# A change to a kernel

A Trainium2 kernel in Tile for eight cores. Each change is traced through the code before it is run; then its result is given, and at the end why.

## The inputs

From the reference program:

~~~python
D_MODEL = 1024
BATCH = 1
SEQ = 256
DEPTH = 2
MIX_WIDTH = D_MODEL
DN_HEAD_DIM = 128
DN_WIDTH = D_MODEL // 2
DN_HEADS = DN_WIDTH // DN_HEAD_DIM
SB_HEAD_DIM = 64
SB_WIDTH = MIX_WIDTH - DN_WIDTH
SB_HEADS = SB_WIDTH // SB_HEAD_DIM
CONV_K = 4
CHUNK = 64
SB_BLOCK = 128
D_FF = 2816
N_EXPERTS = 8
TOP_K = 2
D_FF_EXPERT = 3584
N_DENSE = (DEPTH + 1) // 2
N_MOE = DEPTH // 2
EPS = 1e-6
IN_SPLITS = (DN_WIDTH, DN_WIDTH, DN_WIDTH, DN_WIDTH, DN_HEADS, DN_HEADS, SB_WIDTH, SB_WIDTH, SB_WIDTH)
P_IN = sum(IN_SPLITS)
kernel_name = "hybrid_deltanet_stickbreaking_moe"
_drawn_inputs = setup_float32
def setup_float32(seed: int = 0) -> dict:
    key = jax.random.key(0)
    ks = jax.random.split(key, 19)
    def normal(k, shape, scale):
        return jax.random.normal(k, shape, jnp.float32) * scale
    def gain(k, shape):
        return 1.0 + 0.05 * jax.random.normal(k, shape, jnp.float32)
    x = normal(ks[0], (BATCH, SEQ, D_MODEL), 1.0)
    norm_mix_pre = gain(ks[1], (DEPTH, D_MODEL))
    norm_mix_post = gain(ks[2], (DEPTH, D_MODEL))
    norm_ffn_pre = gain(ks[3], (DEPTH, D_MODEL))
    norm_ffn_post = gain(ks[4], (DEPTH, D_MODEL))
    w_in = normal(ks[5], (DEPTH, D_MODEL, P_IN), D_MODEL ** -0.5)
    conv_w = normal(ks[6], (DEPTH, CONV_K, 3 * DN_WIDTH), CONV_K ** -0.5)
    dn_a_log = jnp.log(jax.random.uniform(ks[7], (DEPTH, DN_HEADS), jnp.float32, 1.0, 16.0))
    dt = jnp.exp(jax.random.uniform(ks[8], (DEPTH, DN_HEADS), jnp.float32, math.log(1e-3), math.log(1e-1)))
    dn_dt_bias = dt + jnp.log(-jnp.expm1(-dt))
    dn_norm_w = gain(ks[9], (DEPTH, DN_HEAD_DIM))
    sb_norm_w = gain(ks[10], (DEPTH, SB_HEAD_DIM))
    w_out = normal(ks[11], (DEPTH, MIX_WIDTH, D_MODEL), MIX_WIDTH ** -0.5)
    ffn_w_gate = normal(ks[12], (N_DENSE, D_MODEL, D_FF), D_MODEL ** -0.5)
    ffn_w_up = normal(ks[13], (N_DENSE, D_MODEL, D_FF), D_MODEL ** -0.5)
    ffn_w_down = normal(ks[14], (N_DENSE, D_FF, D_MODEL), D_FF ** -0.5)
    router_w = normal(ks[15], (N_MOE, D_MODEL, N_EXPERTS), D_MODEL ** -0.5)
    moe_w_gate = normal(ks[16], (N_MOE, N_EXPERTS, D_MODEL, D_FF_EXPERT), D_MODEL ** -0.5)
    moe_w_up = normal(ks[17], (N_MOE, N_EXPERTS, D_MODEL, D_FF_EXPERT), D_MODEL ** -0.5)
    moe_w_down = normal(ks[18], (N_MOE, N_EXPERTS, D_FF_EXPERT, D_MODEL), D_FF_EXPERT ** -0.5)
    return {"x": x, "norm_mix_pre": norm_mix_pre, "norm_mix_post": norm_mix_post,
            "norm_ffn_pre": norm_ffn_pre, "norm_ffn_post": norm_ffn_post, "w_in": w_in,
            "conv_w": conv_w, "dn_a_log": dn_a_log, "dn_dt_bias": dn_dt_bias, "dn_norm_w": dn_norm_w,
            "sb_norm_w": sb_norm_w, "w_out": w_out, "ffn_w_gate": ffn_w_gate, "ffn_w_up": ffn_w_up,
            "ffn_w_down": ffn_w_down, "router_w": router_w, "moe_w_gate": moe_w_gate,
            "moe_w_up": moe_w_up, "moe_w_down": moe_w_down}
def setup_float32(seed=0):
    import zlib
    import numpy as np
    out = dict(_drawn_inputs(seed))
    spreads = {}
    factors = {}
    for name, (base, spread) in spreads.items():
        noise = np.random.default_rng([zlib.crc32(name.encode()), seed]).standard_normal(out[name].shape)
        drawn = base * np.exp(spread * noise) if base else spread * noise
        out[name] = __import__('jax').numpy.asarray(drawn.astype(out[name].dtype))
    for name, factor in factors.items():
        out[name] = (out[name] * factor).astype(out[name].dtype)
    return out
def setup_inputs():
    return {k: jnp.asarray(v).astype(jnp.bfloat16) for k, v in setup_float32(0).items()}
~~~

## The kernel

This version passes the check below. Parts that the changes do not touch are left out, as marked.

~~~python
import math
from concourse import mybir
import concourse.bass as bass
from concourse.kernels.custom_comms.mesh import tile_mesh_einops_device
A = mybir.AluOpType
F = mybir.ActivationFunctionType
BF = mybir.dt.bfloat16
HF = mybir.dt.float16
FP = mybir.dt.float32
I32 = mybir.dt.int32
SYNC = mybir.DependencyInfo(mybir.DependencyClass.Sync, mybir.DependencyReason.DATA)
MESH = ("core_a", "core_b", "hbm")
GROUPS = [list(range(8))]
T = 256
D = 1024
NEG = -30000.0
EPS = 1e-6
FF = 3584
HSCALE = 1.0 / 16.0
def input_shard_spec():
    return {
        "ffn_w_gate": (None, None, MESH),
        "ffn_w_up": (None, None, MESH),
        "ffn_w_down": (None, MESH, None),
        "moe_w_gate": (None, MESH, None, None),
        "moe_w_up": (None, MESH, None, None),
        "moe_w_down": (None, MESH, None, None),
    }
class Kernel:
    def __init__(self, tc, ins, outs):
        self.tc, self.nc, self.ins, self.out = tc, tc.nc, ins, outs[0]
        self.uid = 0
    def nm(self, base):
        self.uid += 1
        return f"{base}_{self.uid}"
    TAGS = {"xn": "A4", "part": "A4", "hc": "A4", "xs": "B4", "rr": "B4", "hr": "C4", "junkx": "D4", "junky": "send", "xo": "recv"}
    def sb(self, tag, shape, dt, pool=None):
        return (pool or self.mix).tile(shape, dt, name=self.nm(tag), tag=self.TAGS.get(tag, tag) if pool is None else tag)
    def ps(self, shape=(128, 512), dt=FP):
        return self.psum.tile(list(shape), dt, name=self.nm("ps"), tag="ps")
    def mm(self, out, lhsT, rhs, start, stop):
        return self.nc.tensor.matmul(out, lhsT, rhs, start=start, stop=stop)
    def warm(self, n, rhs):
        k, cols = rhs.partition_size(), rhs.free_size()
        for _ in range(n):
            self.mm(self.scr[:, 0:cols], self.ident16[0:k], rhs, True, True)
    def act(self, out, in_, func, **kw):
        return self.nc.scalar.activation(out=out, in_=in_, func=func, **kw)
    def tt(self, out, a, b, op, eng=None):
        return (eng or self.nc.vector).tensor_tensor(out=out, in0=a, in1=b, op=op)
    def ts(self, out, a, s1, s2, op0, op1=None, eng=None):
        kw = dict(out=out, in0=a, scalar1=s1, scalar2=s2, op0=op0)
        if op1 is not None:
            kw["op1"] = op1
        return (eng or self.nc.vector).tensor_scalar(**kw)
    def stt(self, out, a, s, b, op0, op1):
        return self.nc.vector.scalar_tensor_tensor(out=out, in0=a, scalar=s, in1=b, op0=op0, op1=op1)
    def cp(self, out, in_, eng=None):
        return (eng or self.nc.vector).tensor_copy(out=out, in_=in_)
    def a2a(self, out, in_):
        tile_mesh_einops_device(self.tc, out, in_, rearrange="R p S f -> S p R f", replica_groups=GROUPS)
    def ag(self, out, in_):
        tile_mesh_einops_device(self.tc, out, in_, repeat="R p f -> S p R f", replica_groups=GROUPS)
    def queue_moe(self):
        wg, wu, wd = (self.ins[k][0, 0] for k in ("moe_w_gate", "moe_w_up", "moe_w_down"))
        q = []
        half = FF // 2
        for h in range(2):
            for k in range(8):
                for dst, src in ((self.mg, wg), (self.mu, wu)):
                    t = dst[k][h]
                    if t is not None:
                        q.append((lambda t=t: t[:], src[k * 128:(k + 1) * 128, h * half:(h + 1) * half]))
        self.pref = [x for x in q if x[0] is not None]
    def queue_late(self, pool):
        wu, wd = (self.ins[k][0, 0] for k in ("moe_w_up", "moe_w_down"))
        half = FF // 2
        for k in self.late_up:
            self.mu[k][1] = pool.tile([128, half], BF, name=f"mu{k}_1")
            self.pref.append((lambda t=self.mu[k][1]: t[:], wu[k * 128:(k + 1) * 128, half:]))
        self.md = [pool.tile([128, 1024], BF, name=f"md{k}") for k in range(28)]
        for k in range(28):
            self.pref.append((lambda t=self.md[k]: t[:], wd[k * 128:(k + 1) * 128, :]))
    def prefetch(self, n, anchor=None):
        for _ in range(min(n, len(self.pref))):
            dst, src = self.pref.pop(0)
            i = self.nc.sync.dma_start(out=dst(), in_=src)
            if anchor is not None:
                self.tc.add_manual_dep(i.ins, anchor.ins.name, SYNC, reason="prefetch pacing")
    def load_win(self, l):
        nc, big = self.nc, self.big
        w = big.tile([128, 8, 578], BF, name=f"win{l}", tag="win")
        src = self.ins["w_in"][l].rearrange("(k p) n -> p k n", p=128)
# ... lines 94 to 106 left out
    def load_wout(self, l, anchor=None):
        w = self.big.tile([128, 8, 1024], BF, name=f"wout{l}", tag="wout")
        src = self.ins["w_out"][l]
        for o in (0, 64):
            d = self.nc.sync.dma_start(out=w[o:o + 64], in_=src[8 * o:8 * o + 512, :].rearrange("(r p) n -> p r n", p=64))
            if anchor is not None:
                self.tc.add_manual_dep(d.ins, anchor.ins.name, SYNC, reason="prefetch pacing")
        return w
    def constants(self):
        nc, c = self.nc, self.const
        g = nc.gpsimd
        def t(name, n, dt):
            return c.tile([128, n], dt, name=name, tag=name)
        self.ones = t("ones", 128, BF)
# ... lines 121 to 127 left out
        def sel(out, in_, cmp, fill, step=1, base=0, cm=-1, pat=None):
            g.affine_select(out=out, in_=in_, pattern=pat or [[step, 128]], compare_op=cmp, fill=fill, base=base,
                            channel_multiplier=cm)
        self.identf = t("identf", 128, FP)
        sel(self.identf[:], onef[:], A.is_equal, 0.0)
        self.ident = t("ident", 128, BF)
# ... lines 134 to 140 left out
        self.tri = t("tri", 128, FP)
        sel(self.tri[:], self.blk[:], A.is_ge, 0.0)
        negb = t("negb", 128, FP)
        self.ts(negb[:], self.blk[:], 1.0, 1e30, A.subtract, A.mult)
        self.mI = t("mI", 128, FP)
        sel(self.mI[:], negb[:], A.is_ge, -1e30)
        self.sneg = t("sneg", 128, BF)
        sel(self.sneg[:], zerof[:], A.is_gt, NEG)
        self.spos = t("spos", 128, BF)
        sel(self.spos[:], zerof[:], A.is_gt, -NEG)
        self.revtri = t("revtri", 128, BF)
# ... lines 152 to 168 left out
    def params(self):
        nc, ins = self.nc, self.ins
        prn = self.const.tile([64, 128], BF, name="prn", tag="prn")
# ... lines 172 to 174 left out
        ad = self.const.tile([128, 2, 8], BF, name="ad", tag="ad")
# ... lines 176 to 178 left out
        self.prm = self.const.tile([128, 96], FP, name="prmT", tag="prmT")
# ... lines 180 to 182 left out
    def params2(self):
        nc, ins = self.nc, self.ins
        prm = self.const.tile([128, 128], BF, name="prm", tag="prm")
# ... lines 186 to 195 left out
    def params3(self, prm):
# ... lines 197 to 200 left out
        self.ad = self.const.tile([128, 2, 2], FP, name="adc", tag="adc")
# ... lines 202 to 204 left out
        self.negA = self.const.tile([128, 2], FP, name="negA", tag="negA")
# ... lines 206 to 208 left out
    def make_diag(self, l, eng):
        dq = self.const.tile([128, 4, 128], BF, name=f"dq{l}", tag=f"dq{l}")
        dk = self.const.tile([128, 4, 128], BF, name=f"dk{l}", tag=f"dk{l}")
        dv = self.const.tile([64, 4, 64], BF, name=f"dv{l}", tag=f"dv{l}")
        r = 4 * l
        for t, n, o in ((dk, 128, 72), (dq, 128, 64), (dv, 64, 80)):
            for j in range(4):
                self.ts(t[:, j, :], self.ident[0:n, 0:n], self.prm[0:n, o + r + j:o + r + j + 1], None, A.mult, eng=eng)
        return dq, dk, dv
    def rsqrt(self, out, in_, scale=1.0, post=None):
        t = self.sb("rsq%d" % in_.free_size(), [128, in_.free_size()], FP)
        n = in_.partition_size()
        self.act(t[0:n], in_, F.Ln, bias=self.eps[0:n, 0:1], scale=scale)
        return self.act(out, t[0:n], F.Exp, scale=-0.5)
    def colnorm(self, y):
        sq = self.sb("nsq", [128, 8, 32], BF)
        self.act(sq[:], y, F.Square)
        p = self.ps()
        for c in range(8):
            self.mm(p[:, 0:32], self.ones[:], sq[:, c, :], c == 0, c == 7)
        if self.scr is not None:
            self.warm(5, sq[:].rearrange("p c t -> p (c t)"))
        r = self.sb("nr", [128, 32], FP)
        self.rsqrt(r[:], p[:, 0:32], scale=1.0 / D)
        return r
    def wvec(self, row):
        return self.prm[:, row:row + 8].unsqueeze(2).to_broadcast([128, 8, 32])
    def residual(self, y, l, row):
        r = self.colnorm(y)
        yw = self.sb("yw", [128, 8, 32], FP)
        self.tt(yw[:], y, self.wvec(row + 8 * l), A.mult)
        self.tt(yw[:], yw[:], r[:].unsqueeze(1).to_broadcast([128, 8, 32]), A.mult)
        self.tt(self.x[:], self.x[:], yw[:], A.add)
    def prenorm(self, l, row, pool=None):
        r = self.colnorm(self.x[:])
        xw = self.sb("xw", [128, 8, 32], FP)
        self.tt(xw[:], self.x[:], self.wvec(row + 8 * l), A.mult)
        h = self.sb("hs", [128, 8, 32], HF, pool)
        self.tt(h[:], xw[:], r[:].unsqueeze(1).to_broadcast([128, 8, 32]), A.mult)
        return h
    def gather_h(self, h):
        hr = self.sb("hr", [128, 8, 8, 32], HF)
        self.warm(10, h[:].rearrange("p c t -> p (c t)"))
        self.ag(hr[:].rearrange("p r c t -> p r (c t)"), h[:].rearrange("p c t -> p (c t)"))
        return (lambda c: hr[:, :, c, :]), hr
    def relayout(self, hr, pool=None):
        hc = self.sb("hc", [128, 8, 8, 32], HF, pool)
        v = hr[:].rearrange("p r c t -> p c r t")
        self.cp(hc[:, 0:5], v[:, 0:5])
        self.act(hc[:, 5:8], v[:, 5:8], F.Copy)
        return hc[:].rearrange("p c r t -> p c (r t)")
    def mixer(self, *a):
        E = mybir.EngineType
        with self.tc.manual_schedule(engines={E.PE, E.DVE}):
            return self.mixer_body(*a)
    def mixer_body(self, l, w, hmov, hstat, loads):
        nc, mm = self.nc, self.mm
        V, S, G = nc.vector, nc.scalar, nc.gpsimd
        dq, dk, dv = self.diag[l]
        def bc2(m):
            return m[:].unsqueeze(1).to_broadcast([128, 2, 128])
        def v2(ap):
            return ap.rearrange("p (b n) -> p b n", b=2)
        def tok(ap):
            return ap.rearrange("p (s t) -> p s t", s=8)
        def proj(out, off):
            for c in range(8):
                last = mm(out, w[:, c, off:off + 128], hmov(c), c == 0, c == 7)
            return last
        send = self.sb("send", [128, 8, 2, 32], FP)
        G.memset(send[64:128, :, 1, :], 0.0)
        cq = self.sb("cq", [128, 2, 260], HF)
        G.memset(cq[:, :, 0:4], 0.0)
        cv = self.sb("cv", [64, 260], HF)
# ... lines 283 to 289 left out
        sqT = self.sb("sqT", [64, 256], HF)
# ... lines 291 to 293 left out
        nskT = self.sb("nskT", [64, 256], HF)
# ... lines 295 to 307 left out
        pz = self.ps()
# ... lines 309 to 316 left out
        gM = self.sb("gM", [128, 2, 128], FP)
# ... lines 318 to 320 left out
        za = self.sb("za", [128, 384], FP)
        self.act(za[:], pz[:, 0:384], F.Abs)
        self.act(za[:], za[:], F.Exp, scale=-1.0)
        pq = self.ps()
        proj(pq[:, 0:256], 0)
        pg = self.ps()
        for b in range(2):
            mm(pg[:, 128 * b:128 * b + 128], gM[:, b, :], self.tri[:], True, True)
        pgn = self.ps()
        mm(pgn[:, 0:2], self.tri[:], gg[:, 0:2], True, True)
        mm(pgn[:, 2:4], self.blk[:], gg[:, 0:2], True, True)
        self.act(za[:], za[:], F.Ln, bias=1.0)
        beta = self.sb("beta", [128, 2], FP)
        self.act(beta[:], gg[:, 2:4], F.Exp)
        self.cp(cq[:, 0, 4:260], pq[:, 0:256])
        dm_ = self.sb("dmI", [128, 256], FP)
        self.tt(v2(dm_[:]), v2(pg[:, 0:256]), bc2(self.mI), A.add)
        ngc = self.sb("ngc", [128, 2], FP)
        self.ts(ngc[:], pgn[:, 0:2], -1.0, None, A.mult)
        eB = self.sb("eB", [128, 256], FP)
        self.act(eB[:], pg[:, 0:256], F.Exp)
        Di = self.sb("Di", [128, 256], FP)
        for b in range(2):
            sl = slice(128 * b, 128 * b + 128)
            last6 = self.act(Di[:, sl], dm_[:, sl], F.Exp, bias=ngc[:, b:b + 1])
        S.preload_act_table_set("silu_and_others")
        pc = self.ps()
        for i, dm in ((1, dk), (0, dq)):
            for j in range(4):
                mm(pc[:, 256 * i:256 * i + 256], dm[:, j, :], cq[:, i, 1 + j:257 + j], j == 0, j == 3)
        s = self.sb("sps", [128, 384], HF)
        self.stt(s[:], pz[:, 0:384], 0.0, za[:], A.max, A.add)
# ... lines 353 to 365 left out
        pcn = self.ps()
        for b in range(2):
            for j in range(4):
                mm(pcn[:, 128 * b:128 * b + 128], cq[:, 1, 1 + j + 128 * b:129 + j + 128 * b], dk[:, j, :], j == 0, j == 3)
        pr = self.ps()
        mm(pr[:, 0:256], self.revtri[:], s[:, 0:256], True, False)
        mm(pr[:, 128:256], self.ones[:], s[:, 256:384], False, False)
        mm(pr[:, 0:256], nskT[:, 0:128], sqT[:], False, False)
        mm(pr[:, 0:128], self.ident[:], self.spos[:], False, True)
        mm(pr[:, 256:384], self.revtri[:], s[:, 256:384], True, False)
        mm(pr[:, 256:384], nskT[:, 128:256], sqT[:, 128:256], False, False)
        mm(pr[:, 256:384], self.ident[:], self.spos[:], False, True)
        for b in range(2):
            for j in range(4):
                mm(pcn[:, 256 + 64 * b:320 + 64 * b], cv[:, 1 + j + 128 * b:129 + j + 128 * b], dv[:, j, :], j == 0, j == 3)
        ks = self.sb("ks", [128, 256], HF)
        siluk = self.act(ks[:], pc[:, 256:512], F.Silu)
        self.prefetch(loads[1], siluk)
        qs = self.sb("qs", [128, 256], HF)
        self.act(qs[:], pc[:, 0:256], F.Silu)
        kvn = self.sb("kvn", [128, 384], FP)
        self.act(kvn[:], pcn[:, 0:384], F.Silu)
        zs = self.sb("zs", [64, 256], FP)
        self.act(zs[:], pvz[64:128, 0:256], F.Silu)
        S.preload_act_table_set("natural_log_exp_and_others")
        sqk = self.sb("sqk", [128, 256], BF)
        self.tt(sqk[:], ks[:], ks[:], A.mult)
        sqq = self.sb("sqq", [128, 256], BF)
        self.tt(sqq[:], qs[:], qs[:], A.mult, eng=G)
        pss = self.ps()
        for b in range(2):
            mm(pss[:, b:b + 1], sqk[:, 128 * b:128 * b + 128], self.ones[:, 0:1], True, True)
        pG = self.ps()
        for b in range(2):
            sl = slice(128 * b, 128 * b + 128)
            mm(pG[:, sl], ks[:, sl], ks[:, sl], True, True)
        bk = self.sb("bk", [128, 2], FP)
        self.ts(bk[:], pss[:, 0:2], EPS, None, A.add)
        V.reciprocal(out=bk[:], in_=bk[:])
        self.tt(bk[:], bk[:], beta[:], A.mult)
# ... lines 406 to 419 left out
        P = self.sb("P1", [128, 2, 128], HF)
        self.tt(P[:], Nd[:], bc2(self.ident16), A.add, eng=G)
        W = self.sb("W", [128, 384], HF)
        self.act(W[:], pr[:, 0:384], F.Exp, scale=-1.0)
        evs = [lambda o, i: self.act(o, i, F.Copy), self.cp]
        def level(n, parts, evac):
            out = self.sb(f"lv{n}", [128, 2, parts[0]], HF)
            for b in range(2):
                p = self.ps()
                parts[1](b, p)
                evac[b](out[:, b], p[:, 0:parts[0]])
            return out
        def lv1(b, p):
            mm(p[:, 0:128], Md[:, b], Nd[:, b], True, True)
            mm(p[:, 128:256], Nd[:, b], Md[:, b], True, True)
        L1 = level(1, (256, lv1), evs)
        lk = self.sb("lk", [128, 2], FP)
        self.act(lk[:], pss[:, 0:2], F.Ln, bias=self.eps[:, 0:1])
        arg = self.sb("arg", [128, 5, 2], FP)
        self.tt(arg[:], self.cf[:].unsqueeze(2).to_broadcast([128, 5, 2]), lk[:].unsqueeze(1).to_broadcast([128, 5, 2]), A.mult)
        anc = self.tt(arg[:], arg[:], base[:], A.add)
        self.prefetch(loads[2], anc)
        sc = self.sb("sc", [128, 5, 2], FP)
        def lv2(b, p):
            N2, M2 = L1[:, b, 0:128], L1[:, b, 128:256]
            mm(p[:, 0:128], M2, N2, True, True)
            mm(p[:, 128:256], N2, M2, True, True)
            mm(p[:, 256:384], M2, P[:, b], True, False)
            mm(p[:, 256:384], self.ident16[:], P[:, b], False, True)
        L2 = level(2, (384, lv2), evs)
        self.act(sc[:], arg[:], F.Exp)
        lq = self.sb("lq", [128, 256], FP)
        self.act(lq[:], psq[:, 0:256], F.Ln, bias=self.eps[:, 0:1])
        na = self.sb("na", [128, 2], FP)
        self.ts(na[:], sc[:, 1, :], -1.0, None, A.mult)
        kd = self.sb("kd", [128, 2, 128], HF)
        R = self.sb("R", [128, 2, 192], HF)
        def rhs(b):
            self.ts(R[:, b, 0:128], kvn[:, 128 * b:128 * b + 128], sc[:, 4, b:b + 1], None, A.mult)
            self.ts(R[:, b, 128:192], kvn[:, 256 + 64 * b:320 + 64 * b], sc[:, 0, b:b + 1], None, A.mult)
        rhs(0)
        def lv3(b, p):
            N4, M4, P2 = L2[:, b, 0:128], L2[:, b, 128:256], L2[:, b, 256:384]
            mm(p[:, 0:128], N4, M4, True, True)
            mm(p[:, 128:256], M4, P2, True, False)
            mm(p[:, 128:256], self.ident16[:], P2, False, True)
        L3 = level(3, (256, lv3), evs)
        pMo = self.ps((128, 1024), HF)
# ... lines 468 to 474 left out
        def lv4(b, p):
            M8, P3 = L3[:, b, 0:128], L3[:, b, 128:256]
            mm(p[:, 0:128], M8, P3, True, False)
            mm(p[:, 0:128], self.ident16[:], P3, False, True)
        X = level(4, (128, lv4), evs)
# ... lines 480 to 483 left out
        def lv5(b, p):
            mm(p[:, 0:128], Mo[:, b], X[:, b], True, True)
            mm(p[:, 128:256], X[:, b], Mo[:, b], True, True)
            mm(p[:, 256:448], X[:, b], R[:, b], True, True)
        L5 = level(5, (448, lv5), evs)
        pb = self.ps()
        mm(pb[64:128, 0:256], svn[:, 0, :], W[:, 0:256], True, False)
        mm(pb[64:128, 128:256], svn[:, 1, :], W[:, 256:384], False, True)
        qd = self.sb("qd", [128, 256], HF)
        self.tt(qd[:], qn[:], eB[:], A.mult, eng=G)
        def lv6(b, p):
            EN, EM, R1 = L5[:, b, 0:128], L5[:, b, 128:256], L5[:, b, 256:448]
            mm(p[:, 0:128], EM, EN, True, True)
            mm(p[:, 128:320], EN, R1, True, False)
            mm(p[:, 128:320], self.ident16[:], R1, False, True)
        L6 = level(6, (320, lv6), evs)
        pA = self.ps()
# ... lines 501 to 503 left out
        aT = self.sb("aT", [128, 2, 128], HF)
        wT = self.sb("wT", [128, 2, 128], HF)
        u = self.sb("u", [128, 2, 64], FP)
        vn = self.sb("vn", [128, 2, 64], HF)
# ... lines 508 to 520 left out
        osq = self.sb("osq", [128, 256], BF)
        zw = self.sb("zw", [64, 256], FP)
        self.ts(zw[:], zs[:], self.prm[0:64, 88 + l:89 + l], None, A.mult, eng=G)
        S16s = []
        S32 = None
        po = None
        for n in range(4):
            b, hh = n // 2, n % 2
            r = slice(64 * hh, 64 * hh + 64)
            if n:
                pvn = self.ps()
                mm(pvn[:, 0:64], wT[:, b], S16s[-1][:], True, True)
                anc = self.stt(vn[r, b, :], pvn[r, 0:64], na[r, b:b + 1], u[r, b, :], A.mult, A.add)
                if n == 1:
                    self.prefetch(loads[3], anc)
            if n < 3:
                pS = self.ps()
                mm(pS[:, 0:64], kd[r, b, :], vn[r, b, :], True, True)
                S16 = self.sb(f"S16_{n}", [128, 64], HF)
                Sn = self.sb(f"S32_{n}", [128, 64], FP)
# ... lines 541 to 543 left out
                else:
                    gl = eB[:, 64 * n + 63:64 * n + 64]
                    self.stt(S16[:], S32[:], gl, pS[:, 0:64], A.mult, A.add)
                    if n < 2:
                        self.stt(Sn[:], S32[:], gl, pS[:, 0:64], A.mult, A.add)
                S32 = Sn
            if hh == 0:
                po = self.ps()
                sl = slice(128 * b, 128 * b + 128)
                self.stt(aT[:, b], pA[:, sl], sc[:, 2, b:b + 1], Di[:, sl], A.mult, A.mult)
            o = po[0:64, 64 * hh:64 * hh + 64]
            mm(o, vn[r, b, :], aT[r, b, 64 * hh:64 * hh + 64], True, n == 0)
            if n:
                mm(o, S16s[n - 1][:], qd[:, 64 * n:64 * n + 64], False, True)
            if n < 3:
                S16s.append(S16)
                self.warm(2, S16[:].unsqueeze(1).to_broadcast([128, 3, 64]))
            if n == 0:
                self.act(osq[64:128], pb[64:128, 0:256], F.Square)
                mm(pb[64:128, 256:512], self.ones[64:128, 0:64], osq[64:128], True, True)
                rb = self.sb("rb", [128, 256], FP)
                t = self.sb("rbt", [128, 256], FP)
                self.act(t[64:128], pb[64:128, 256:512], F.Ln, bias=self.eps[64:128, 0:1], scale=1.0 / 64)
                self.act(rb[64:128], t[64:128], F.Exp, scale=-0.5)
            if n == 2:
                self.stt(send[64:128, :, 0, :], tok(pb[64:128, 0:256]), self.prm[64:128, 88 + l:89 + l], tok(rb[64:128]), A.mult, A.mult)
            if hh == 1:
                sl = slice(128 * b, 128 * b + 128)
                def tk(ap):
                    return ap.rearrange("p (s t) -> p s t", s=4)
                self.act(osq[0:64, sl], po[0:64, 0:128], F.Square)
                self.tt(send[0:64, 4 * b:4 * b + 4, 0, :], tk(po[0:64, 0:128]), tk(zw[:, sl]), A.mult)
                pos = self.ps()
                mm(pos[0:64, 0:128], self.ones[0:64, 0:64], osq[0:64, sl], True, True)
                self.act(send[0:64, 4 * b:4 * b + 4, 1, :], tk(pos[0:64, 0:128]), F.Copy)
        self.warm(9, osq[:])
        return send
    def outproj(self, l, send, w):
        recv = self.sb("recv", [128, 8, 2, 32], FP)
        self.a2a(recv[:].rearrange("p r a t -> p r (a t)"), send[:].rearrange("p s a t -> p s (a t)"))
        ss = self.sb("oss", [64, 4, 32], FP)
        r5 = recv[0:64].rearrange("p (j e) a t -> p j e a t", e=2)
        self.anchor = self.tt(ss[:], r5[:, :, 0, 1, :], r5[:, :, 1, 1, :], A.add)
        rs = self.sb("ors", [64, 4, 32], FP)
        lt = self.sb("olt", [64, 128], FP)
        self.act(lt[:], ss[:].rearrange("p j t -> p (j t)"), F.Ln, bias=self.eps[0:64, 0:1], scale=1.0 / 128)
        self.act(rs[:].rearrange("p j t -> p (j t)"), lt[:], F.Exp, scale=-0.5)
        pm = self.sb("pm", [128, 8, 32], HF)
        self.act(pm[64:128], recv[64:128, :, 0, :], F.Copy)
        p5 = pm[0:64].rearrange("p (j e) t -> p j e t", e=2)
        for e in range(2):
            self.tt(p5[:, :, e, :], r5[:, :, e, 0, :], rs[:], A.mult)
        py = self.ps()
        for c in range(8):
            for r in range(8):
                self.mm(py[:, 32 * c:32 * c + 32], w[:, r, 128 * c:128 * c + 128], pm[:, r, :], r == 0, r == 7)
        return py[:, 0:256].rearrange("p (c t) -> p c t", c=8)
    def ffn(self, wg, wu, wd, hmov, started):
# ... lines 602 to 617 left out
        part = self.sb("part", [128, 8, 8, 32], HF)
# ... lines 619 to 628 left out
        return part
    def reduce_scatter(self, part, rr, scale, pool=None):
        self.a2a(rr, part)
        if self.scr is not None:
            self.warm(10, part[:, 7, :])
        p = self.ps()
        ident = self.ident16 if scale == 1.0 else self.id16s
        for r in range(8):
            last = self.mm(p[:, 0:256], ident[:], rr[:, r], r == 0, r == 7)
        self.anchor = last
        return p[:, 0:256].rearrange("p (c t) -> p c t", c=8)
    def moe(self, h, pool, psum):
        nc, tc, mm = self.nc, self.tc, self.mm
        V, S, G = nc.vector, nc.scalar, nc.gpsimd
        def sb(tag, shape, dt):
            return self.sb(tag, shape, dt, pool)
        self.queue_late(pool)
        t14 = pool.tile([128, 7168], BF, name="t14a", tag="t14")
        hr = t14[:, 0:2048].bitcast(HF).rearrange("p (r c t) -> p r c t", r=8, c=8)
        self.ag(t14[:, 0:2048].bitcast(HF).rearrange("p (r f) -> p r f", r=8), h[:].rearrange("p c t -> p (c t)"))
        self.prefetch(2, self.anchor)
        gu = [psum.tile([128, 2, 256], FP, name=f"gu{i}") for i in range(3)]
        yp = [psum.tile([128, 2, 256], FP, name=f"yp{i}") for i in range(4)]
        misc = psum.tile([128, 512], FP, name="misc")
        for t in gu:
            V.memset(t[:], 0.0)
        hc = t14[:, 2048:4096].bitcast(HF).rearrange("p (c r t) -> p c r t", c=8, r=8)
# ... lines 656 to 658 left out
        hc = t14[:, 2048:4096].bitcast(HF).rearrange("p (c t) -> p c t", c=8)
# ... lines 660 to 696 left out
        pos = sb("pos", [128, 3], FP)
# ... lines 698 to 718 left out
        nc.tensor.move_shape([reg], [[(1, n)]])
        def dyn(ap):
            return ap.shape_from_register(reg)
        t14 = pool.tile([128, 7168], BF, name="t14b", tag="t14")
        hid = t14[:].rearrange("p (f n) -> p f n", f=28)
        for f in range(28):
# ... lines 725 to 729 left out
            sg = pool.tile([128, 256], BF, name=f"msg{f}", tag=f"msg{f % 3}")
# ... lines 731 to 733 left out
        PT = sb("PT", [128, 2, 256], BF)
# ... lines 735 to 748 left out
        t14 = pool.tile([128, 7168], BF, name="t14c", tag="t14")
# ... lines 750 to 756 left out
        part = t14[:, 2048:4096].bitcast(HF).rearrange("p (s c t) -> p s c t", s=8, c=8)
# ... lines 758 to 767 left out
    def run(self):
        tc, nc, ins = self.tc, self.nc, self.ins
        self.pid_s = nc.sync.partition_id()
        self.pid_g = nc.gpsimd.partition_id()
        self.late_up = list(range(8))
        with tc.manual_schedule(engines={mybir.EngineType.Activation}), tc.tile_pool(name="const", bufs=1) as self.const:
            mw_cm = tc.tile_pool(name="mw", bufs=1, side="right")
            mw = mw_cm.__enter__()
            def wt(n, k, h):
                if n == "mu" and h == 1 and k in self.late_up:
                    return None
                return mw.tile([128, FF // 2], BF, name=f"{n}{k}_{h}")
            self.mg = [[wt("mg", k, h) for h in range(2)] for k in range(8)]
            self.mu = [[wt("mu", k, h) for h in range(2)] for k in range(8)]
            with (
                tc.tile_pool(name="big", bufs=1) as self.big,
                tc.tile_pool(name="mix", bufs=1) as self.mix,
                tc.tile_pool(name="scr", bufs=1, space=bass.MemoryType.PSUM) as scr,
                tc.tile_pool(name="ps", bufs=7, space=bass.MemoryType.PSUM) as self.psum,
            ):
                self.scr = scr.tile([128, 512], FP, name="scr")
                h = self.front()
            with (
                tc.tile_pool(name="moe", bufs=1, reuse_waits="tile") as pool,
                tc.tile_pool(name="ps2", bufs=1, space=bass.MemoryType.PSUM, reuse_waits="tile") as ps2,
            ):
                part, rr = self.moe(h, pool, ps2)
                mw_cm.__exit__(None, None, None)
                with tc.tile_pool(name="fin", bufs=1, side="right", reuse_waits="tile") as fin:
                    self.tail(part, rr, fin, ps2)
    def front(self):
        tc, nc, ins = self.tc, self.nc, self.ins
        xn = self.sb("xn", [128, 2, 1024], BF)
# ... lines 801 to 805 left out
        w_in = self.load_win(0)
        prm = self.params2()
        ssx = self.sb("ssx", [128, 2], FP)
        junk = self.sb("junkx", [128, 1024], BF)
        junk2 = self.sb("junky", [128, 1024], BF)
# ... lines 811 to 815 left out
        xs = self.sb("xs", [128, 2, 1024], HF)
        self.ts(xs[:, 0, :], xn[:, 0, :], r0[:, 0:1], None, A.mult)
        self.act(xs[:, 1, :], xn[:, 1, :], F.Copy, scale=r0[:, 1:2])
        hT = self.sb("hr", [128, 8, 256], HF)
# ... lines 820 to 831 left out
        xo = self.sb("xo", [32, 1024], BF)
        nc.sync.dma_start(out=xo[:], in_=ins["x"][0, bass.ds(self.pid_s * 32, 32), :])
        self.params3(prm)
        rwt = self.const.tile([128, 8, 9], BF, name="rw", tag="rw")
# ... lines 836 to 840 left out
        wg = self.big.tile([128, 8, 352], BF, name="fwg", tag="fwg")
        wu = self.big.tile([128, 8, 352], BF, name="fwu", tag="fwu")
        wd = self.big.tile([128, 3, 1024], BF, name="fwd", tag="fwd")
# ... lines 844 to 853 left out
        send = self.mixer(0, w_in, lambda c: hT[:, c, :], lambda c, b: hT[:, c, 128 * b:128 * b + 128], (5, 0, 0, 0))
        w_in = self.load_win(1)
        self.diag.append(self.make_diag(1, nc.gpsimd))
        y = self.outproj(0, send, w_out)
        self.prefetch(2, self.anchor)
        self.residual(y, 0, 16)
        h = self.prenorm(0, 32)
        hmov, _ = self.gather_h(h)
        def started(inst):
            self.w_out1 = self.load_wout(1, inst)
            self.prefetch(2, inst)
        part = self.ffn(wg, wu, wd, hmov, started)
        w_out = self.w_out1
        rr = self.sb("rr", [128, 8, 256], HF)
        y = self.reduce_scatter(part[:].rearrange("p s c t -> p s (c t)"), rr[:], 1.0 / HSCALE)
        self.prefetch(2, self.anchor)
        self.residual(y, 0, 48)
        h = self.prenorm(1, 0)
        hmov, hr = self.gather_h(h)
        hc = self.relayout(hr)
        hstat = lambda c, b: hc[:, c, 128 * b:128 * b + 128]
        send = self.mixer(1, w_in, hmov, hstat, (6, 3, 3, 2))
        y = self.outproj(1, send, w_out)
        self.residual(y, 1, 16)
        h = self.prenorm(1, 32, self.const)
        onef = self.const.tile([128, 128], FP, name="onef2", tag="onef2")
        nc.vector.memset(onef[:], 1.0)
        self.stri = self.const.tile([128, 128], BF, name="stri", tag="stri")
        nc.gpsimd.affine_select(out=self.stri[:], in_=onef[:], pattern=[[1, 128]], compare_op=A.is_gt, fill=0.0, base=0,
                                channel_multiplier=-1)
        self.iota = self.const.tile([128, 256], FP, name="iota", tag="iota")
        nc.gpsimd.iota(self.iota[:], pattern=[[1, 256]], base=0, channel_multiplier=0, allow_small_or_imprecise_dtypes=True)
        return h
    def tail(self, part, rr, pool, ps2):
# ... lines 888 to 890 left out
        self.sb = lambda tag, shape, dt, p=None: sb0(tag, shape, dt, p or pool)
        self.ps = lambda shape=(128, 512), dt=FP: ps2.tile(list(shape), dt, name=self.nm("psf"), tag="misc")
# ... lines 893 to 896 left out
        po = self.ps((32, 1024), BF)
        for c in range(8):
            nc.tensor.transpose(po[:, 128 * c:128 * c + 128], xb[:, c, :], self.ident[:])
        xn = self.sb("xnat", [32, 1024], BF)
        self.cp(xn[:], po[:])
        xa = pool.tile([128, 8192], BF, name="xall", tag="xall")[0:32].rearrange("p (r d) -> p r d", r=8)
        self.ag(xa, xn[:])
        nc.sync.dma_start(out=self.out[0].rearrange("(r t) d -> t r d", t=32), in_=xa)
def kernel(tc, ins, outs):
    Kernel(tc, ins, outs).run()
~~~

## The check

Each version is built for the chip and then run in the instruction-level simulator with its race detector on. The run must end, and the outputs must be finite and agree with the reference within bounds. A version can fail by a data race, a semaphore race, a deadlock, NaN or inf, wrong values, a read of memory that it has not written, or a refusal by the build. The simulator fills memory that was never written with NaN and refuses most reads of bytes that still belong to an earlier tile. Tile gives a tile its slot at its first write; tiles of one tag take their slots in the order in which the code first writes them, while other ready work may be reordered; a deadlock over slots is found when the kernel is built.

## Change 1, to the kernel above

~~~diff
--- before.py
+++ after.py
@@ -33,7 +33,7 @@
     def nm(self, base):
         self.uid += 1
         return f"{base}_{self.uid}"
-    TAGS = {"xn": "A4", "part": "A4", "hc": "A4", "xs": "B4", "rr": "B4", "hr": "C4", "junkx": "D4", "junky": "send", "xo": "recv"}
+    TAGS = {"xn": "A4", "part": "A4", "hc": "A4", "xs": "B4", "rr": "B4", "hr": "C4", "junkx": "D4", "lq": "gM", "rbt": "zr", "rb": "za", "yw": "eB", "xw": "Di", "junky": "send", "xo": "recv"}
     def sb(self, tag, shape, dt, pool=None):
         return (pool or self.mix).tile(shape, dt, name=self.nm(tag), tag=self.TAGS.get(tag, tag) if pool is None else tag)
     def ps(self, shape=(128, 512), dt=FP):
@@ -142,7 +142,7 @@
         sel(self.tri[:], self.blk[:], A.is_ge, 0.0)
         negb = t("negb", 128, FP)
         self.ts(negb[:], self.blk[:], 1.0, 1e30, A.subtract, A.mult)
-        self.mI = t("mI", 128, FP)
+        self.mI = t("mI", 128, BF)
         sel(self.mI[:], negb[:], A.is_ge, -1e30)
         self.sneg = t("sneg", 128, BF)
         sel(self.sneg[:], zerof[:], A.is_gt, NEG)
@@ -246,6 +246,45 @@
         h = self.sb("hs", [128, 8, 32], HF, pool)
         self.tt(h[:], xw[:], r[:].unsqueeze(1).to_broadcast([128, 8, 32]), A.mult)
         return h
+    def residual_prenorm(self, y, l, row, l2, row2, pool=None):
+        b3 = [128, 8, 32]
+        def colsum(p, src):
+            for c in range(8):
+                self.mm(p, self.ones[:], src[:, c, :], c == 0, c == 7)
+        sy = self.sb("nsq", b3, BF)
+        self.act(sy[:], y, F.Square)
+        p = self.ps()
+        pA, pB, pC = self.ps(), self.ps(), self.ps()
+        sx = self.sb("nsx", b3, BF)
+        self.act(sx[:], self.x[:], F.Square)
+        yw = self.sb("yw", b3, FP)
+        self.tt(yw[:], y, self.wvec(row + 8 * l), A.mult)
+        colsum(p[:, 0:32], sy)
+        colsum(pA[:, 0:32], sx)
+        sw = self.sb("nsw", b3, BF)
+        self.act(sw[:], yw[:], F.Square)
+        xy = self.sb("nxy", b3, BF)
+        self.stt(xy[:], yw[:], 2.0, self.x[:], A.mult, A.mult)
+        colsum(pC[:, 0:32], sw)
+        colsum(pB[:, 0:32], xy)
+        self.warm(3, sw[:].rearrange("p c t -> p (c t)"))
+        r = self.sb("nr", [128, 32], FP)
+        self.rsqrt(r[:], p[:, 0:32], scale=1.0 / D)
+        t = self.sb("nt", [128, 32], FP)
+        self.tt(t[:], r[:], pC[:, 0:32], A.mult)
+        self.tt(t[:], t[:], pB[:, 0:32], A.add)
+        self.tt(t[:], t[:], r[:], A.mult)
+        self.tt(t[:], t[:], pA[:, 0:32], A.add)
+        self.ts(t[:], t[:], 0.0, None, A.max)
+        self.tt(yw[:], yw[:], r[:].unsqueeze(1).to_broadcast(b3), A.mult)
+        self.tt(self.x[:], self.x[:], yw[:], A.add)
+        xw = self.sb("xw", b3, FP)
+        self.tt(xw[:], self.x[:], self.wvec(row2 + 8 * l2), A.mult)
+        r2 = self.sb("nr2", [128, 32], FP)
+        self.rsqrt(r2[:], t[:], scale=1.0 / D)
+        h = self.sb("hs", b3, HF, pool)
+        self.tt(h[:], xw[:], r2[:].unsqueeze(1).to_broadcast(b3), A.mult)
+        return h
     def gather_h(self, h):
         hr = self.sb("hr", [128, 8, 8, 32], HF)
         self.warm(10, h[:].rearrange("p c t -> p (c t)"))
@@ -321,35 +360,37 @@
         za = self.sb("za", [128, 384], FP)
         self.act(za[:], pz[:, 0:384], F.Abs)
         self.act(za[:], za[:], F.Exp, scale=-1.0)
-        pq = self.ps()
-        proj(pq[:, 0:256], 0)
-        pg = self.ps()
-        for b in range(2):
-            mm(pg[:, 128 * b:128 * b + 128], gM[:, b, :], self.tri[:], True, True)
         pgn = self.ps()
         mm(pgn[:, 0:2], self.tri[:], gg[:, 0:2], True, True)
         mm(pgn[:, 2:4], self.blk[:], gg[:, 0:2], True, True)
-        self.act(za[:], za[:], F.Ln, bias=1.0)
+        pgm, pg = self.ps(), self.ps()
+        for b in range(2):
+            mm(pgm[:, 128 * b:128 * b + 128], gM[:, b, :], self.tri[:], True, False)
+            mm(pgm[:, 128 * b:128 * b + 128], self.ident[:], self.mI[:], False, True)
+        for b in range(2):
+            mm(pg[:, 128 * b:128 * b + 128], gM[:, b, :], self.tri[:], True, True)
+        ngc = self.sb("ngc", [128, 2], FP)
+        self.ts(ngc[:], pgn[:, 0:2], -1.0, None, A.mult)
+        zr = self.sb("zr", [128, 384], FP)
+        self.ts(zr[:], pz[:, 0:384], 0.0, None, A.max)
+        pc = self.ps()
+        def conv(i, dm):
+            for j in range(4):
+                mm(pc[:, 256 * i:256 * i + 256], dm[:, j, :], cq[:, i, 1 + j:257 + j], j == 0, j == 3)
+        conv(1, dk)
+        pq = self.ps()
+        proj(pq[:, 0:256], 0)
+        self.cp(cq[:, 0, 4:260], pq[:, 0:256])
         beta = self.sb("beta", [128, 2], FP)
         self.act(beta[:], gg[:, 2:4], F.Exp)
-        self.cp(cq[:, 0, 4:260], pq[:, 0:256])
-        dm_ = self.sb("dmI", [128, 256], FP)
-        self.tt(v2(dm_[:]), v2(pg[:, 0:256]), bc2(self.mI), A.add)
-        ngc = self.sb("ngc", [128, 2], FP)
-        self.ts(ngc[:], pgn[:, 0:2], -1.0, None, A.mult)
+        Di = self.sb("Di", [128, 256], FP)
+        for b in range(2):
+            sl = slice(128 * b, 128 * b + 128)
+            last6 = self.act(Di[:, sl], pgm[:, sl], F.Exp, bias=ngc[:, b:b + 1])
         eB = self.sb("eB", [128, 256], FP)
-        self.act(eB[:], pg[:, 0:256], F.Exp)
-        Di = self.sb("Di", [128, 256], FP)
-        for b in range(2):
-            sl = slice(128 * b, 128 * b + 128)
-            last6 = self.act(Di[:, sl], dm_[:, sl], F.Exp, bias=ngc[:, b:b + 1])
+        last6 = self.act(eB[:], pg[:, 0:256], F.Exp)
+        conv(0, dq)
         S.preload_act_table_set("silu_and_others")
-        pc = self.ps()
-        for i, dm in ((1, dk), (0, dq)):
-            for j in range(4):
-                mm(pc[:, 256 * i:256 * i + 256], dm[:, j, :], cq[:, i, 1 + j:257 + j], j == 0, j == 3)
-        s = self.sb("sps", [128, 384], HF)
-        self.stt(s[:], pz[:, 0:384], 0.0, za[:], A.max, A.add)
         base = self.sb("base", [128, 5, 2], FP)
         G.memset(base[:], 0.0)
         self.cp(base[:, 1, :], gg[:, 2:4])
@@ -367,38 +408,30 @@
         for b in range(2):
             for j in range(4):
                 mm(pcn[:, 128 * b:128 * b + 128], cq[:, 1, 1 + j + 128 * b:129 + j + 128 * b], dk[:, j, :], j == 0, j == 3)
-        pr = self.ps()
-        mm(pr[:, 0:256], self.revtri[:], s[:, 0:256], True, False)
-        mm(pr[:, 128:256], self.ones[:], s[:, 256:384], False, False)
-        mm(pr[:, 0:256], nskT[:, 0:128], sqT[:], False, False)
-        mm(pr[:, 0:128], self.ident[:], self.spos[:], False, True)
-        mm(pr[:, 256:384], self.revtri[:], s[:, 256:384], True, False)
-        mm(pr[:, 256:384], nskT[:, 128:256], sqT[:, 128:256], False, False)
-        mm(pr[:, 256:384], self.ident[:], self.spos[:], False, True)
-        for b in range(2):
-            for j in range(4):
-                mm(pcn[:, 256 + 64 * b:320 + 64 * b], cv[:, 1 + j + 128 * b:129 + j + 128 * b], dv[:, j, :], j == 0, j == 3)
         ks = self.sb("ks", [128, 256], HF)
         siluk = self.act(ks[:], pc[:, 256:512], F.Silu)
         self.prefetch(loads[1], siluk)
         qs = self.sb("qs", [128, 256], HF)
         self.act(qs[:], pc[:, 0:256], F.Silu)
+        sqk = self.sb("sqk", [128, 256], BF)
+        self.tt(sqk[:], ks[:], ks[:], A.mult)
+        sqq = self.sb("sqq", [128, 256], BF)
+        self.tt(sqq[:], qs[:], qs[:], A.mult, eng=G)
+        pG = self.ps()
+        for b in range(2):
+            sl = slice(128 * b, 128 * b + 128)
+            mm(pG[:, sl], ks[:, sl], ks[:, sl], True, True)
+        pss = self.ps()
+        for b in range(2):
+            mm(pss[:, b:b + 1], sqk[:, 128 * b:128 * b + 128], self.ones[:, 0:1], True, True)
+        for b in range(2):
+            for j in range(4):
+                mm(pcn[:, 256 + 64 * b:320 + 64 * b], cv[:, 1 + j + 128 * b:129 + j + 128 * b], dv[:, j, :], j == 0, j == 3)
         kvn = self.sb("kvn", [128, 384], FP)
         self.act(kvn[:], pcn[:, 0:384], F.Silu)
         zs = self.sb("zs", [64, 256], FP)
         self.act(zs[:], pvz[64:128, 0:256], F.Silu)
         S.preload_act_table_set("natural_log_exp_and_others")
-        sqk = self.sb("sqk", [128, 256], BF)
-        self.tt(sqk[:], ks[:], ks[:], A.mult)
-        sqq = self.sb("sqq", [128, 256], BF)
-        self.tt(sqq[:], qs[:], qs[:], A.mult, eng=G)
-        pss = self.ps()
-        for b in range(2):
-            mm(pss[:, b:b + 1], sqk[:, 128 * b:128 * b + 128], self.ones[:, 0:1], True, True)
-        pG = self.ps()
-        for b in range(2):
-            sl = slice(128 * b, 128 * b + 128)
-            mm(pG[:, sl], ks[:, sl], ks[:, sl], True, True)
         bk = self.sb("bk", [128, 2], FP)
         self.ts(bk[:], pss[:, 0:2], EPS, None, A.add)
         V.reciprocal(out=bk[:], in_=bk[:])
@@ -419,8 +452,6 @@
         self.stt(No[:, 1], pG[:, 128:256], bk[:, 1:2], Do[:, 128:256], A.mult, A.mult)
         P = self.sb("P1", [128, 2, 128], HF)
         self.tt(P[:], Nd[:], bc2(self.ident16), A.add, eng=G)
-        W = self.sb("W", [128, 384], HF)
-        self.act(W[:], pr[:, 0:384], F.Exp, scale=-1.0)
         evs = [lambda o, i: self.act(o, i, F.Copy), self.cp]
         def level(n, parts, evac):
             out = self.sb(f"lv{n}", [128, 2, parts[0]], HF)
@@ -432,7 +463,10 @@
         def lv1(b, p):
             mm(p[:, 0:128], Md[:, b], Nd[:, b], True, True)
             mm(p[:, 128:256], Nd[:, b], Md[:, b], True, True)
+        self.act(za[:], za[:], F.Ln, bias=1.0)
+        s = self.sb("sps", [128, 384], HF)
         L1 = level(1, (256, lv1), evs)
+        self.tt(s[:], zr[:], za[:], A.add)
         lk = self.sb("lk", [128, 2], FP)
         self.act(lk[:], pss[:, 0:2], F.Ln, bias=self.eps[:, 0:1])
         arg = self.sb("arg", [128, 5, 2], FP)
@@ -447,6 +481,15 @@
             mm(p[:, 256:384], M2, P[:, b], True, False)
             mm(p[:, 256:384], self.ident16[:], P[:, b], False, True)
         L2 = level(2, (384, lv2), evs)
+        self.warm(3, L1[:, 0, 0:128])
+        pr = self.ps()
+        mm(pr[:, 0:256], self.revtri[:], s[:, 0:256], True, False)
+        mm(pr[:, 128:256], self.ones[:], s[:, 256:384], False, False)
+        mm(pr[:, 0:256], nskT[:, 0:128], sqT[:], False, False)
+        mm(pr[:, 0:128], self.ident[:], self.spos[:], False, True)
+        mm(pr[:, 256:384], self.revtri[:], s[:, 256:384], True, False)
+        mm(pr[:, 256:384], nskT[:, 128:256], sqT[:, 128:256], False, False)
+        mm(pr[:, 256:384], self.ident[:], self.spos[:], False, True)
         self.act(sc[:], arg[:], F.Exp)
         lq = self.sb("lq", [128, 256], FP)
         self.act(lq[:], psq[:, 0:256], F.Ln, bias=self.eps[:, 0:1])
@@ -464,6 +507,9 @@
             mm(p[:, 128:256], M4, P2, True, False)
             mm(p[:, 128:256], self.ident16[:], P2, False, True)
         L3 = level(3, (256, lv3), evs)
+        self.warm(3, L2[:, 0, 0:128])
+        W = self.sb("W", [128, 384], HF)
+        self.act(W[:], pr[:, 0:384], F.Exp, scale=-1.0)
         pMo = self.ps((128, 1024), HF)
         for b in range(2):
             nc.tensor.transpose(pMo[:, 128 * b:128 * b + 128], No[:, b], self.ident16[:])
@@ -486,6 +532,7 @@
             mm(p[:, 128:256], X[:, b], Mo[:, b], True, True)
             mm(p[:, 256:448], X[:, b], R[:, b], True, True)
         L5 = level(5, (448, lv5), evs)
+        self.warm(2, X[:, 0, 0:128])
         pb = self.ps()
         mm(pb[64:128, 0:256], svn[:, 0, :], W[:, 0:256], True, False)
         mm(pb[64:128, 128:256], svn[:, 1, :], W[:, 256:384], False, True)
@@ -521,21 +568,46 @@
         osq = self.sb("osq", [128, 256], BF)
         zw = self.sb("zw", [64, 256], FP)
         self.ts(zw[:], zs[:], self.prm[0:64, 88 + l:89 + l], None, A.mult, eng=G)
+        for b in range(2):
+            sl = slice(128 * b, 128 * b + 128)
+            self.stt(aT[:, b], pA[:, sl], sc[:, 2, b:b + 1], Di[:, sl], A.mult, A.mult)
         S16s = []
         S32 = None
         po = None
+        def out(n):
+            b, hh = n // 2, n % 2
+            r = slice(64 * hh, 64 * hh + 64)
+            o = po[0:64, 64 * hh:64 * hh + 64]
+            mm(o, vn[r, b, :], aT[r, b, 64 * hh:64 * hh + 64], True, n == 0)
+            if n:
+                mm(o, S16s[n - 1][:], qd[:, 64 * n:64 * n + 64], False, True)
+        def tk(ap):
+            return ap.rearrange("p (s t) -> p s t", s=4)
+        def finish(b):
+            sl = slice(128 * b, 128 * b + 128)
+            self.act(osq[0:64, sl], po[0:64, 0:128], F.Square)
+            self.tt(send[0:64, 4 * b:4 * b + 4, 0, :], tk(po[0:64, 0:128]), tk(zw[:, sl]), A.mult)
+            pos = self.ps()
+            mm(pos[0:64, 0:128], self.ones[0:64, 0:64], osq[0:64, sl], True, True)
+            self.act(send[0:64, 4 * b:4 * b + 4, 1, :], tk(pos[0:64, 0:128]), F.Copy)
         for n in range(4):
             b, hh = n // 2, n % 2
             r = slice(64 * hh, 64 * hh + 64)
+            if hh == 0:
+                po = self.ps()
             if n:
                 pvn = self.ps()
                 mm(pvn[:, 0:64], wT[:, b], S16s[-1][:], True, True)
+                if n != 2:
+                    out(n - 1)
                 anc = self.stt(vn[r, b, :], pvn[r, 0:64], na[r, b:b + 1], u[r, b, :], A.mult, A.add)
                 if n == 1:
                     self.prefetch(loads[3], anc)
             if n < 3:
                 pS = self.ps()
                 mm(pS[:, 0:64], kd[r, b, :], vn[r, b, :], True, True)
+                if n == 1:
+                    out(1)
                 S16 = self.sb(f"S16_{n}", [128, 64], HF)
                 Sn = self.sb(f"S32_{n}", [128, 64], FP)
                 if n == 0:
@@ -547,17 +619,7 @@
                     if n < 2:
                         self.stt(Sn[:], S32[:], gl, pS[:, 0:64], A.mult, A.add)
                 S32 = Sn
-            if hh == 0:
-                po = self.ps()
-                sl = slice(128 * b, 128 * b + 128)
-                self.stt(aT[:, b], pA[:, sl], sc[:, 2, b:b + 1], Di[:, sl], A.mult, A.mult)
-            o = po[0:64, 64 * hh:64 * hh + 64]
-            mm(o, vn[r, b, :], aT[r, b, 64 * hh:64 * hh + 64], True, n == 0)
-            if n:
-                mm(o, S16s[n - 1][:], qd[:, 64 * n:64 * n + 64], False, True)
-            if n < 3:
                 S16s.append(S16)
-                self.warm(2, S16[:].unsqueeze(1).to_broadcast([128, 3, 64]))
             if n == 0:
                 self.act(osq[64:128], pb[64:128, 0:256], F.Square)
                 mm(pb[64:128, 256:512], self.ones[64:128, 0:64], osq[64:128], True, True)
@@ -565,17 +627,12 @@
                 t = self.sb("rbt", [128, 256], FP)
                 self.act(t[64:128], pb[64:128, 256:512], F.Ln, bias=self.eps[64:128, 0:1], scale=1.0 / 64)
                 self.act(rb[64:128], t[64:128], F.Exp, scale=-0.5)
-            if n == 2:
+            if n == 1:
+                finish(0)
                 self.stt(send[64:128, :, 0, :], tok(pb[64:128, 0:256]), self.prm[64:128, 88 + l:89 + l], tok(rb[64:128]), A.mult, A.mult)
-            if hh == 1:
-                sl = slice(128 * b, 128 * b + 128)
-                def tk(ap):
-                    return ap.rearrange("p (s t) -> p s t", s=4)
-                self.act(osq[0:64, sl], po[0:64, 0:128], F.Square)
-                self.tt(send[0:64, 4 * b:4 * b + 4, 0, :], tk(po[0:64, 0:128]), tk(zw[:, sl]), A.mult)
-                pos = self.ps()
-                mm(pos[0:64, 0:128], self.ones[0:64, 0:64], osq[0:64, sl], True, True)
-                self.act(send[0:64, 4 * b:4 * b + 4, 1, :], tk(pos[0:64, 0:128]), F.Copy)
+            if n == 3:
+                out(3)
+                finish(1)
         self.warm(9, osq[:])
         return send
     def outproj(self, l, send, w):
@@ -856,8 +913,7 @@
         self.diag.append(self.make_diag(1, nc.gpsimd))
         y = self.outproj(0, send, w_out)
         self.prefetch(2, self.anchor)
-        self.residual(y, 0, 16)
-        h = self.prenorm(0, 32)
+        h = self.residual_prenorm(y, 0, 16, 0, 32)
         hmov, _ = self.gather_h(h)
         def started(inst):
             self.w_out1 = self.load_wout(1, inst)
@@ -867,15 +923,13 @@
         rr = self.sb("rr", [128, 8, 256], HF)
         y = self.reduce_scatter(part[:].rearrange("p s c t -> p s (c t)"), rr[:], 1.0 / HSCALE)
         self.prefetch(2, self.anchor)
-        self.residual(y, 0, 48)
-        h = self.prenorm(1, 0)
+        h = self.residual_prenorm(y, 0, 48, 1, 0)
         hmov, hr = self.gather_h(h)
         hc = self.relayout(hr)
         hstat = lambda c, b: hc[:, c, 128 * b:128 * b + 128]
         send = self.mixer(1, w_in, hmov, hstat, (6, 3, 3, 2))
         y = self.outproj(1, send, w_out)
-        self.residual(y, 1, 16)
-        h = self.prenorm(1, 32, self.const)
+        h = self.residual_prenorm(y, 1, 16, 1, 32, self.const)
         onef = self.const.tile([128, 128], FP, name="onef2", tag="onef2")
         nc.vector.memset(onef[:], 1.0)
         self.stri = self.const.tile([128, 128], BF, name="stri", tag="stri")
~~~

### Trace

1. The diff, in order.
- `TAGS`: `lq`→`gM`, `rbt`→`zr`, `rb`→`za`, `yw`→`eB`, `xw`→`Di`, all in `mix` (bufs=1).
- `constants`: `mI` becomes BF.
- New `residual_prenorm`: tiles `nsx`, `nsw`, `nxy`, `nt`, `nr2`; four `ps` tiles.
- Mixer, first part: `pgm` takes the mask through PE, `dm_` goes, `zr` is new, `conv(1)` moves before the q projection.
- Mixer, middle: `pr`, `s`, `W` and the `za` Ln move later; `pG`, `pss` move earlier; warm calls are added.
- Mixer, last loop: `aT` up front, `out`/`finish` closures, loop warm removed.
- `front`: three residual+prenorm pairs become `residual_prenorm`.

2. Shared tags: does any new tenant write while the old one still has a later reader?
- `gM` is read by the `pgm` and `pg` matmuls; `lq` is written by ACT after `L2`.
- `zr` is last read by `self.tt(s[:], zr[:], za[:], A.add)`, after `L1`; `rbt` is written at n == 0 of the last loop. The same line is the last read of `za`, ahead of `rb`.
- `eB` is read by `qd` and by `gl` at n = 1, 2. `Di` is read by `aT`. `yw` and `xw` come after `outproj`.
- In layer 1, `eB` and `Di` follow the readers of `yw` and `xw` in `residual_prenorm`.
Each handover runs forward in code order, so no slot wait points at a later instruction. `rb` and `rbt` write and read only partitions 64:128, so no unwritten half is read.

3. Space. Added per partition: `zr` 1536, three BF tiles of 512, two of 128: 3328 bytes. Removed separate slots: `lq`, `rbt`, `rb`, `yw`, `xw`, `dmI`, 1024 each: 6144. `mI` also shrinks by 256. The tenants are no larger than their slots (1024 into 1024, 1024 into 1536). The pools get smaller.

4. `mI` in BF. `sel(self.mI[:], negb[:], A.is_ge, -1e30)` writes BF from an FP input, as `sneg` does from `zerof`. Values are 0 or about -1e30, finite in bf16. Then `mm(pgm…, self.ident[:], self.mI[:], False, True)` gives identᵀ·mI = mI; zero times -1e30 stays zero, so no NaN. Both operands are BF in SBUF. For each b the opening fp32 matmul has start and the mask matmul accumulates at once; the b = 1 start comes only after the b = 0 group is complete. The Trainium skill's PSUM page says `first_mm` clears bits over the bank, not data, so b = 0 survives. `Exp` with bias `ngc` gives 0 where masked and the old value elsewhere.

5. `conv(1, dk)` before the q projection: who writes `cq[:, 1]`? That line is left out. The old code read `cq[:, 1]` in its conv, and every old line from the `za` allocation up to that conv is printed; only `cq[:, 0, 4:260]` is written there. The write of slot 1 therefore lies before `za`, still ahead of the new read. `conv(0, dq)` follows `self.cp(cq[:, 0, 4:260], …)`. Its start flag clears bits of `pc`, whose half 256:512 is already finished.

6. PSUM slots with 7 buffers, PE and DVE and ACT in program order. Around the q projection: `pz`, `pgn`, `pgm`, `pg`, `pc`, `pq` make 6. Does `pq` wait on something behind itself? `pz` is freed by Abs and by the `zr` op, neither of which needs `pc` or `pq`, so 5 remain. Previously `pz` lived until `s`. Tiles written in the left-out lines cannot be counted exactly. `pgm` and `pg` are freed by `Di` and `eB`, which precede the silu load and need no later PE work. At `pG`/`pss` there is no `pr` any more, so that peak falls. Later, `pr` lives from after `L2` until `W` after `L3`, beside two level tiles, `psq` and briefly `pMo`. No cycle appears.

7. Cross-engine order in the middle. PE: q,k natural convs into `pcn`, `pG` (needs `ks` from ACT), `pss` (needs `sqk` from DVE), then the `cv` conv. ACT: `ks`, `qs`, then `kvn`, which needs the `cv` conv. `ks` and `qs` need only `pc`; `sqk` needs only `ks`. The chain is acyclic.
`za` Ln now follows the `natural_log_exp_and_others` preload, which the skill's ScalarE page lists with both ln and exp. Then `s = zr + za`, equal to max(z,0)+ln(1+e^-|z|) as before. `pr` follows `s` on PE, and `W` follows `pr` and precedes its use in `pb`.

8. Last loop by hand.
- n = 0: `po` bound; `pS` matmul; `S16_0` appended; `rb` computed.
- n = 1: `pvn` uses `S16s[0]`; `out(0)` writes cols 0:64 with stop; `vn` for n = 1; `pS`; `out(1)` uses `vn[64:128, 0]` and `S16s[0]`, cols 64:128; `S16_1` appended; `finish(0)`.
- n = 2: `po` rebound; `pvn` from `S16s[1]`; no `out`; `S16_2` appended.
- n = 3: `pvn` from `S16s[2]`; `out(2)` uses `S16s[1]` and the second `po`; `vn`; then `out(3)` with `S16s[2]`; `finish(1)`.
Could a closure see the wrong `po`? `finish(0)` runs before the rebinding at n = 2, and `out(2)` after it. Every `out` pair is closed before the next start in the bank. All four send blocks are written, plus the `pb` half at n = 1, after `rb`. `aT` early reads `pA`, `sc`, `Di`, all written before.

9. Waits inside that loop: the `pos` matmul of `finish(0)` waits for ACT's Square of `po`, which waits for `out(1)`, earlier on PE. Live tiles are about `pb`, `po`, `pvn`, `pS`, `pos`; `pA` is freed by `aT`. No stall.

10. `residual_prenorm` algebra. New x = x + r·yw, so Σx² = pA + r·(pB + r·pC) with pA = Σx², pB = Σ2·yw·x, pC = Σyw². The code forms (r·pC + pB)·r + pA, then clamps at 0. `sw` and `xy` read `yw` before it is scaled in place, and `sx` reads the old x; these are tile dependencies, so Tile orders them. Each VectorE op has at most one PSUM input: `r` with `pC`, `t` with `pB`, `t` with `pA`. Rounding of the squares to BF matches the old `nsq`; `xy` in BF adds errors of order 2⁻⁹ per term, averaged over 1024 terms, and nothing indicates strong cancellation.
PSUM: `py`, `p`, `pA`, `pC`, `pB` are five of seven, first written in that order. `rsq32` is reused by the second `rsqrt` after the first Exp, in ACT order.

11. `warm` calls write `self.scr`, present throughout `front`; their operands have 128 partitions and at most 256 columns. `tail` is left out in part; the old `residual` and `prenorm` methods stay defined, and a call with an explicit pool keeps its raw tag.

12. Weighing. No printed line shows a fault. The riskiest new accesses are `conv(1, dk)` reading `cq[:, 1]` early, closed by the fully printed old stretch in which only slot 0 is written, and the PSUM tiles around `pq`, closed by the `zr` op freeing `pz`. The residual doubt lies in left-out tiles of that pool and in the numeric margin of the bf16 cross term. The forecast is a pass.

Verdict before the run: it passes the check (chance of passing: 83 in 100).

### Result

The version failed with a data race.

~~~text
concourse.bass_interp.WorkerRaceCondition: Worker process crashed during simulation: 1 (exit code 1), 2 (exit code 1), 3 (exit code 1), 4 (exit code 1), 5 (exit code 1), 6 (exit code 1), 7 (exit code 1), 8 (exit code 1)
Worker 1 raised bass_rust.PsumBankConflict: PSUM bank conflict (core 0): PE WRITE(ps_111_666) and the earlier PE WRITE(ps_111_666) both use PSUM bank 7, partitions 0-31, and nothing orders them: the earlier instruction is PE instruction #362 and engine PE is only synchronized with PE instructions through #360. PSUM collision: two Tensor Engine matmuls from different row tiles (stationary operands at SBUF partitions 0 and 64, tiling mode 64x64) write the same PSUM bank quadrant (partitions 0-63 and 0-63) without ordering. The PE array runs different row tiles of one tiling mode concurrently; on [cut]
Prior Instruction I-681 :  PE Matmult out=[dt.float32@ps_111_666_set:[[512, 64], [1, 64]]] in=[dt.float16@aT_101_640_set:[[256, 64], [1, 64]], dt.float16@vn_104_643_set:[[128, 64], [1, 64]]] start_tensor_calc=True stop_tensor_calc=True tile_size=(64, 64) tile_position=(0, 0) ldweights=False  update:S[PE_88]++1 layer=timed_kernel
Current Instruction I-685 :  PE Matmult out=[dt.float32@ps_111_666_set+64:[[512, 64], [1, 64]]] in=[dt.float16@aT_101_640_set+16448:[[256, 64], [1, 64]], dt.float16@vn_104_643_set+8192:[[128, 64], [1, 64]]] start_tensor_calc=True stop_tensor_calc=False tile_size=(64, 64) tile_position=(64, 0) ldweights=False  update:S[PE_88]++1 layer=timed_kernel
Prior Instruction Traceback:
File "kernel.py", line 960, in kernel
Kernel(tc, ins, outs).run()
File "kernel.py", line 846, in run
h = self.front()
File "kernel.py", line 911, in front
send = self.mixer(0, w_in, lambda c: hT[:, c, :], lambda c, b: hT[:, c, 128 * b:128 * b + 128],
~~~

## Trying a fix

The message, cut at its end, names two PE writes to `ps_111_666`, which is `po`. The prior write, I-681, has `aT` and `vn` from partition 0, tile position (0, 0), columns 0:64: the matmul of `out(0)`. The current one, I-685, starts at partition 64, position (64, 0), `+64`: the first of `out(1)`. They are different row tiles in one bank, so queue order is not enough. `out(1)` waits for `vn`, whose `stt` reads `pvn`. Before the change `out(0)` preceded the `pvn` matmul, so that wait covered it. The change issues `out(n - 1)` after `pvn`: the wait reaches #360, not #362. The repair can put `out(n - 1)` inside that chain. Issuing it before `pvn` does so without another instruction, and mends the same order of `out(2)` and `out(3)`.

~~~diff
--- before.py
+++ after.py
@@ -597,8 +597,8 @@
                 po = self.ps()
             if n:
+                if n != 2:
+                    out(n - 1)
                 pvn = self.ps()
                 mm(pvn[:, 0:64], wT[:, b], S16s[-1][:], True, True)
-                if n != 2:
-                    out(n - 1)
                 anc = self.stt(vn[r, b, :], pvn[r, 0:64], na[r, b:b + 1], u[r, b, :], A.mult, A.add)
                 if n == 1:
~~~

With `out(n - 1)` ahead of `pvn`, the PE count that the `vn` op waits for includes it, and the later row-64 matmul waits for `vn`. Its operands are ready by then: `vn`, `aT`, `qd` and, for n = 3, `S16s[1]`. No tile is added; only the first writes of `po` and `pvn` swap, with seven PSUM slots and no dependence of `out` on `pvn`. What remains is a fault hidden behind the first, or the values of the new norm. Chance of passing: 86 in 100.

The patched version passed the check.

The run confirms that issuing `out(n - 1)` ahead of `pvn` removes the reported conflict and brings out no other failure; the patched version was not run on a chip. The patch cures the fault and keeps the rest of the change. It gives up the placing of `pvn` ahead of `out(n - 1)`, so `pvn` and the `vn` op now queue behind those matmuls. The move at n = 3 was not tested alone.

## Why change 1 failed

The deciding rule is in the message and on the Trainium skill's PSUM page: different row tiles of one tiling mode may not write one bank × quadrant unordered. The two writes reported here are to disjoint columns, so that does not help. In the passing kernel each `po` matmul stood before the next step's `pvn`, so the wait on `vn` covered it.

The same page measured this hazard between two row tiles as error 1004, or silently wrong sums for very narrow outputs. Whether these two matmuls would overlap on a chip, with the DVE op on `pvn` and the `pS` matmul between them, is not run.

The trace in hindsight. Step 8 went wrong. It said "Every `out` pair is closed before the next start in the bank", checking start and stop flags and the binding of `po`, and treated program order on PE as enough within one bank. It listed "`out(0)` writes cols 0:64" and "`out(1)`" with "cols 64:128" without noting that `r = slice(64 * hh, 64 * hh + 64)` puts their operands in different row tiles.

The order that step 8 itself printed, `pvn` first and `out(0)` after it, would have shown it. The same order stood at n = 3 for `out(2)` and `out(3)`, with a full-row matmul between them; no message reports that pair, and the patched version moves it too.

Step 9 looked only for stalls, and step 12 ranked `conv(1, dk)` and the PSUM tiles around `pq` as the risks, missing the loop. Its sentence "No printed line shows a fault" was false: the lines of the loop that are in the diff show the order that failed. Step 7 also calls the natural convs into `pcn` "q,k"; the printed lines read only `cq[:, 1]` with `dk`, so they are for k alone, a slip without bearing on the result. The byte sums of step 3 recount correctly.

To carry over. When matmuls whose operands cover only part of the 128 partitions write one PSUM bank × quadrant, and they or the PE work around them are moved, note each operand's start partition. Where two of them are different row tiles of one tiling mode, check that a semaphore wait, here the one on `vn`, or an explicit drain still holds the later matmul until the earlier one has completed.
